# A change to a kernel

A Trainium2 kernel in raw Bass. Each change is traced through the code before it is run; then its result is given, and at the end why.

## The inputs

From the reference program:

~~~python
D_MODEL = 2048
BATCH = 1
SEQ = 256
DEPTH = 2
GRID_W = 64
CTX_LEN = 256
HD = 64
H_A = 8
D_A = H_A * HD
H_B = 12
HKV_B = 4
D_B = H_B * HD
KV_B = HKV_B * HD
H_C = 6
NOPE_C = 128
ROPE_DIM = 64
QK_C = NOPE_C + ROPE_DIM
V_C = 128
D_C = H_C * V_C
Q_LORA = 768
KV_LORA = 512
D_MIX = D_A + D_B + D_C
N_IN = 3 * D_A + D_B + 2 * KV_B + Q_LORA + KV_LORA + ROPE_DIM + D_MIX
NA_ROWS = 8
NA_COLS = 16
SW_WINDOW = 128
SW_BLOCK = 128
Q_BLOCK = 128
ROPE_BASE = 10000.0
ADA_SCALE = 0.5
EPS = 1e-6
NEG_INF = -1e30
DEPTH_2 = 1
N_META = 16
POOL_WIDTH = D_MODEL
POOL_WINDOWS = (2, 4, 8, 16)
N_POOL_GROUPS = len(POOL_WINDOWS)
POOL_GROUP = POOL_WIDTH // N_POOL_GROUPS
CONV_WIDTH = D_MODEL
CONV_K = 3
N_BRANCHES = 2
FFN_HIDDEN = ((8 * D_MODEL // 3 + 255) // 256) * 256
IN_PROJ_WIDTH = POOL_WIDTH + 3 * CONV_WIDTH + N_BRANCHES * D_MODEL
_drawn_inputs = setup_inputs
def setup_inputs(seed=0):
    out = dict(first_inputs(seed))
    for name, value in second_inputs(seed + 1).items():
        if name != "x":
            out[name + "_2"] = value
    return out
def setup_inputs(seed=0):
    import zlib
    import numpy as np
    out = dict(_drawn_inputs(seed))
    spreads = {}
    factors = {'norm_w': 8.0,
     'b_ada': 8.0,
     'qn_a': 8.0,
     'kn_a': 8.0,
     'rpb_a': 8.0,
     'qn_b': 8.0,
     'kn_b': 8.0,
     'sink_b': 8.0,
     'qa_norm': 8.0,
     'kva_norm': 8.0,
     'w_qb': 3.327,
     'qn_c': 8.0,
     'kn_c': 8.0,
     'norm_mix_g_2': 2.993,
     'b_gate_2': 8.0,
     'pool_scale_2': 47.021,
     'norm_ffn_g_2': 20.173,
     'norm_final_g_2': 7.772}
    for name, (base, spread) in spreads.items():
        noise = np.random.default_rng([zlib.crc32(name.encode()), seed]).standard_normal(out[name].shape)
        drawn = base * np.exp(spread * noise) if base else spread * noise
        out[name] = __import__('jax').numpy.asarray(drawn.astype(out[name].dtype))
    for name, factor in factors.items():
        out[name] = (out[name] * factor).astype(out[name].dtype)
    return out
~~~

## The kernel

This version passes the check below. Parts that the changes do not touch are left out, as marked.

~~~python
import concourse.bass as bass
import numpy as np
from concourse import mybir
F32 = mybir.dt.float32
F32R = mybir.dt.float32r
ALU = mybir.AluOpType
ACT = mybir.ActivationFunctionType
AXX = mybir.AxisListType.X
P = 128
D = 2048
DT = D // P
L = 256
LC = 256
DEPTH = 2
# ... lines 15 to 21 left out
META = 16
N2 = META + L
FFN = 5632
FT = FFN // P
# ... lines 26 to 31 stand in the diff
NT = 33
T_QN, T_QR, T_KR, T_KN, T_VC = 0, 6, 10, 16, 22
T_COPY_C = (13, 14, 15, 28, 29, 30)
# ... lines 35 to 49 left out
class Mark:
    __slots__ = ("of", "v")
    def __init__(self, of, v):
        self.of, self.v = of, v
class Count:
    def __init__(self, prog, handle=None, step=1):
        self.prog, self.handle, self.step, self.v = prog, handle, step, 0
        prog.counts.append(self)
    def inc(self, ins):
        ins.then_inc(self.handle, self.step)
# ... lines 60 to 63 left out
class Prog:
    def __init__(self, nc):
        self.nc, self.counts, self.marks = nc, [], []
        self.turn = None
        self.start, self.stride = {}, {}
        self.body = 0
        self.nsem = 0
    def sem(self, name, step=1):
        self.nsem += 1
        return Count(self, self.nc.alloc_semaphore(name), step)
# ... lines 74 to 77 left out
    def wait(self, eng, *marks):
        best = {}
        for m in marks:
            if m is None:
                continue
            if isinstance(m, (list, tuple)):
                for x in m:
                    if x is not None and (x.of not in best or best[x.of] < x.v):
                        best[x.of] = x.v
            elif m.of not in best or best[m.of] < m.v:
                best[m.of] = m.v
        for of, v in best.items():
            eng.wait_ge(of.handle, self.value(of, v))
    def repeat(self, n, body):
        if n <= 3:
            for i in range(n):
                body(i)
            return
        assert self.turn is None
        body(0)
        start = {c: c.v for c in self.counts}
        body(1)
        after = {c: c.v for c in self.counts}
        self.marks = []
        with self.nc.Fori(2, n) as turn:
            self.turn, self.start = turn, start
            self.stride = {c: after[c] - start[c] for c in self.counts}
            self.body = 1
            body(turn)
        self.turn, self.body = None, 0
        for c in self.counts:
            assert c.v - after[c] == self.stride[c]
            c.v += (n - 3) * self.stride[c]
        for m in self.marks:
            m.v += (n - 3) * self.stride[m.of]
        self.marks = []
def host_chunks():
    out = []
    def stage(name, layer, kt, groups, mt):
        kpc = CH // (mt * P)
        for cols in groups:
            for k0 in range(0, kt, kpc):
                out.append((name, layer, k0, min(kpc, kt - k0), cols))
    def span(a, n):
# ... lines 122 to 127 stand in the diff
    qb_cols = [(qb + h * HD, qb + h * HD + HD) for h in B_ORDER]
    z_cols = [(z, z + 512)] + [(z + 512 + h * HD, z + 512 + h * HD + HD) for h in B_ORDER] + [
        (z + 1280, z + 2048)]
    def grouped(cols):
        flat = [c for a, b in cols for c in range(a, b, HD)]
        return [[(c, c + HD) for c in flat[i:i + 8]] for i in range(0, len(flat), 8)]
    for l in range(DEPTH):
        stage("w_in", l, DT, grouped(z_cols), 4)
# ... lines 136 to 141 stand in the diff
        flat = [x for a, b in c for x in range(a, b, HD)]
        stage("w_qb", l, 6, [[(x, x + HD) for x in flat[i:i + 6]] for i in range(0, 18, 6)], 3)
        c = [(h * 256, h * 256 + NOPE) for h in range(H_C)]
# ... lines 145 to 150 stand in the diff
    for j in range(4):
        for part in (2, 3, 1):
            stage("w_in_2", None, DT, span(part * D + j * 512, 512), 4)
# ... lines 154 to 162 left out
def build(nc, stream, xT, metaT, const_d, param_d, sel_d, rpb_d, z_d, x_d, out_d, dbg=None):
    pr = Prog(nc)
    wait, value = pr.wait, pr.value
    SP, AC, VE, PO, PE = nc.sync, nc.scalar, nc.vector, nc.gpsimd, nc.tensor
# ... lines 167 to 173 stand in the diff
    def dve(ins):
        return dve_n.inc(ins)
    def pool(ins):
        return pool_n.inc(ins)
    def pe(ins):
        return pe_n.inc(ins)
# ... lines 180 to 189 left out
    def own(name, shape, dt=F32):
# ... lines 191 to 196 left out
    cond4 = own("cond4", [P, DT, 4], F32R)
    wq8 = own("wq8", [P, 8])
    nsink = own("nsink", [P, H_B])
    stat = own("stat", [P, 4, 4])
    raw = own("raw", [P, RING, CH])
    whi = own("whi", [P, RING, CH], F32R)
    wlo = own("wlo", [P, RING, CH], F32R)
    block = region(153600)
    HB = 16 * 512 * 4
    HH = sb("hi", [P, DT, 512], F32R, block)
    HL = sb("lo", [P, DT, 512], F32R, block + HB)
    T = sb("T", [P, NT, 512], F32, block + 2 * HB)
    tmp_at = block + 2 * HB + NT * 2048
    TMP = sb("tmp", [P, 10, 512], F32, tmp_at)
    arow = sb("arow", [4, 512], F32, tmp_at)
# ... lines 212 to 215 left out
    NB = DT * N2 * 4
    PH = sb("pooled_hi", [P, DT, N2], F32R, block)
    PL = sb("pooled_lo", [P, DT, N2], F32R, block + NB)
# ... lines 219 to 230 left out
    RES = sb("res", [P, DT, N2], F32, res_at)
    T2 = sb("tmp2", [P, 8, N2 + 16], F32, block + 3 * NB)
    T3 = sb("tmp3", [P, 4, N2], F32, t3_at)
    T4 = sb("tmp4", [P, 4, N2], F32, hn_at)
    CV = sb("cv", [P, 4, N2 + 2], F32, block + 5 * NB)
    PS = nc.alloc_psum_tensor("ps", [P, 8, 512], F32)
    def C(name, rows=P):
        a, b = CONST[name]
        return const[0:rows, a:b]
    def Pm(name, i, n=1):
        a = PARAM[name][0] + i
        return param[:, a:a + n]
    ident = C("ident")
    def load(q, eng, out, in_):
        return load_n[q].inc(eng.dma_start(out, in_))
    def store(q, eng, out, in_):
        return store_n[q].inc(eng.dma_start(out, in_))
# ... lines 248 to 254 stand in the diff
        wait(SP, raw_free[s])
        landed = raw_n[s].inc(SP.dma_start(raw[:, s, 0:width], stream[value(chunk, chunk.v)][:, 0:width]))
        chunk.v += 1
        wait(AC, landed, hl_free[s])
        rounded = act(AC.activation(whi[:, s, 0:width], raw[:, s, 0:width], ACT.Copy))
        wait(VE, rounded, landed, hl_free[s])
        split = dve(VE.tensor_tensor(wlo[:, s, 0:width], raw[:, s, 0:width],
                                     whi[:, s, 0:width].bitcast(F32), ALU.subtract))
        raw_free[s] = split
# ... lines 264 to 291 stand in the diff
                        PE.matmul(o, wh, hi[:, k, 0:n], start=(k == 0), stop=False)
# ... lines 293 to 313 stand in the diff
    silu_c = act(AC.activation(cond[:, :, :].rearrange("p a b -> p (a b)"), param[:, a0:a0 + 2 * DT], ACT.Silu))
    wait(AC, silu_c)
    chi = act(AC.activation(cond4[:, :, 0:2], cond[:, :, :], ACT.Copy))
    wait(VE, chi)
    cond_ready = dve(VE.tensor_tensor(cond4[:, :, 2:4], cond[:, :, :], cond4[:, :, 0:2].bitcast(F32),
                                      ALU.subtract))
    s0 = PARAM["sink"][0]
    for l in range(DEPTH):
        for j, (name, scale) in enumerate((("qn_a", HD ** -0.5), ("qn_b", HD ** -0.5),
                                           ("qn_n", QK_C ** -0.5), ("qn_r", QK_C ** -0.5))):
            consts_ready = dve(VE.tensor_scalar(wq8[:, 4 * l + j:4 * l + j + 1], Pm(name, l), float(scale),
                                                None, ALU.mult))
# ... lines 326 to 364 stand in the diff
        i = r[0] % n
        r[0] += 1
        return i, r
    def root(src, dst, marks, n, mean_scale=1.0):
        wait(AC, *marks)
# ... lines 370 to 372 left out
        return dve(VE.reciprocal(dst, dst)), r
    def layer(l, x_tiles, x_ready):
        last = l == DEPTH - 1
# ... lines 376 to 455 stand in the diff
        jobs = [(T_QA + t, "pair", t, nq) for t in range(4)]
        jobs += [(T_KA + t, "pair", 4 + t, 512) for t in range(4)]
        jobs += [(T_QB + t, "pair", 8 + t, nq) for t in range(6)]
# ... lines 459 to 463 left out
        wait(PO, all_done)
# ... lines 465 to 483 left out
        done = fan_in(jobs, 34, lhs1, 7)
        rr, _ = root(PS[0:34, 7, :], TMP[0:34, 4, :], [done], 512)
        weights = {T_QA: (wq8[:, 4 * l:4 * l + 1], 4), T_KA: (Pm("kn_a", l), 4),
                   T_QB: (wq8[:, 4 * l + 1:4 * l + 2], 6), T_KB: (Pm("kn_b", l), 2)}
        def spread(n, tile, lhs, rhs, wgt, cols, free, rows=slice(0, P), src=None):
# ... lines 489 to 497 left out
        free = [None] * 4
        normed = {}
        for n, (tile, kind, t, cols) in enumerate(jobs):
# ... lines 501 to 510 left out
        def rope(tiles, marks, tmp=(6, 7)):
# ... lines 512 to 514 left out
            for n, tile in enumerate(tiles):
                b, i = n % 4, n % 2
                wait(PE, free[b], marks[tile])
# ... lines 518 to 521 left out
                wait(PO, m)
# ... lines 523 to 530 left out
        def turn_values(t0, nf, marks):
            wait(PE, marks)
            flat = T[:, t0:t0 + nf, :].rearrange("p a b -> p (a b)")
            for t in range(4):
                for f in range(nf):
                    at = (t * nf + f) * P
                    mm = PE.transpose(PS[:, at // 512, at % 512:at % 512 + P],
# ... lines 538 to 550 left out
        wait(SP, everything())
# ... lines 552 to 558 left out
        for t in range(2):
            wait(VE, Mark(load_n[2 + t], load_n[2 + t].v))
            masked.append(dve(VE.tensor_tensor(bias[t][:, :, :], bias[t][:, :, :],
                                               C("cols").unsqueeze(1).to_broadcast([P, 4 * H_A, 64]), ALU.add)))
        wait(VE, everything())
        wait(AC, everything())
        wait(PE, everything(), masked)
        wait(PO, everything(), *z_stored)
        ns = dve(VE.tensor_scalar(nsink[:, :], param[:, s0 + H_B * l:s0 + H_B * (l + 1)], -1.0, None, ALU.mult))
        wait(VE, ns)
        wait(AC, ns)
# ... lines 570 to 576 stand in the diff
                mm = PE.matmul(PS[:, b, c0:c0 + cn], lt, rt_, start=(j == 0), stop=(j == len(terms) - 1),
                               skip_group_check=True)
            scored = pe(mm)
            i = u % 4
            wait(VE, scored, state["stat"][i])
            S = PS[:, b, 0:nk]
            mx = dve(VE.tensor_reduce(stat[:, i, 0:1], S, AXX, ALU.max, negate=True))
            if sinks is not None:
                wait(VE, mx)
                mx = dve(VE.tensor_tensor(stat[:, i, 0:1], stat[:, i, 0:1], sinks[0], ALU.min))
            wait(AC, mx, state["P"][b], state["stat"][i])
# ... lines 588 to 605 stand in the diff
            for kt in range(nk // P):
                mm = PE.transpose(PS[:, tb, kt * P:(kt + 1) * P], TMP[:, b, kt * P:(kt + 1) * P], ident)
            m = pe(mm)
            state["P"][b] = m
            src = PS[:, tb, 0:nk].rearrange("p (a b) -> p a b", b=P)
            dst = pt[:, :, q0:q0 + P]
# ... lines 612 to 621 left out
        PT = {(0, False): PTL, (0, True): PTC, (1, False): pt_up,
              (1, True): TMP[:, 3, :].rearrange("p (k q) -> p k q", q=256)}
        def halves_apart(i, tile):
            wait(AC, state["last_s"][i % 2])
            a = act(AC.activation(q_up[:, i % 2, 0:nq], T[:, tile, 0:nq], ACT.Copy, scale=C("halves")[:, 1:2]))
            wait(AC, a)
            state["q"] = act(AC.activation(T[:, tile, 0:nq], T[:, tile, 0:nq], ACT.Copy,
                                           scale=C("halves")[:, 0:1]))
            return state["q"]
        def y_tile(idx, turn, heads, score_terms, v_of, v_rows, y_index, sinks_of, zbuf):
            zi = load(zbuf + 2, PO, TMP[:, zbuf, 0:nq], z_d[y_index][:, 0:nq])
            zin = [zi]
            us = [(h, 2 * c + j) for c in range(streams) for h in range(heads) for j in range(2)]
            pt_marks = {}
            def after(u, h, qt, b, pn):
                ctx_ = qt >= 2
                pt_marks[(h, qt)] = turned(u, b, pn, 256 if ctx_ else 512, PT[(h, ctx_)], P * (qt % 2),
                                           state["PT"][ctx_])
                if qt % 2 == 0 or h < heads - 1:
                    return
                wait(PE, list(pt_marks.values()))
                if not ctx_:
                    wait(PE, state["O"])
                c0 = 256 * ctx_
                kts = [2, 3] if ctx_ else [0, 1, 2, 3]
                for n, kt in enumerate(kts):
                    for hh in range(heads):
                        mm = PE.matmul(PS[v_rows(hh), 5, c0:c0 + 256], v_of(hh, kt), PT[(hh, ctx_)][:, n, :],
                                       start=(n == 0), stop=(n == len(kts) - 1))
# ... lines 651 to 657 stand in the diff
                state["O"] = y1
                state["zfree"][zbuf] = y1
                wait(AC, y1)
                y2 = act(AC.activation(HH[:, y_index, 0:nq], TMP[:, 4, 0:nq], ACT.Copy))
                wait(VE, y2)
                state["y"] = dve(VE.tensor_tensor(HL[:, y_index, 0:nq], TMP[:, 4, 0:nq],
                                                  HH[:, y_index, 0:nq].bitcast(F32), ALU.subtract))
# ... lines 665 to 682 stand in the diff
        q_apart = [halves_apart(0, q_tiles[0])]
        def next_queries(n):
# ... lines 685 to 687 left out
        for i in range(4):
            next_queries(i)
            def terms(h, qt, i=i):
                q = (q_up[:, i % 2, :] if h else T[:, T_QA + i, :])[:, P * qt:P * qt + P]
                if qt >= 2:
                    return [(q, T[:, T_KA + i, 256:512], 0, 256)]
                return [(q, T[:, T_KA + i, :], 0, 512),
                        (C("rev"), bias[qt][:, 2 * i + h::H_A, :], 0, 256)]
            def v_of(h, kt, i=i):
                return T[:, T_VA + kt, P * i + 64 * h:P * i + 64 * h + 64]
            zb = 6 + i % 2
            wait(PO, state["zfree"][zb])
            y_tile(i, None, 2, terms, v_of, half, i, None, zb)
            state["last_s"][i % 2] = state["scored"]
        for i in range(6):
            kvt = i // 3
            next_queries(4 + i)
            def terms(h, qt, i=i, kvt=kvt):
                q = (q_up[:, i % 2, :] if h else T[:, T_QB + i, :])[:, P * qt:P * qt + P]
# ... lines 707 to 712 left out
            def v_of(h, kt, kvt=kvt):
                c = 256 * kt + P * kvt + 64 * h
                return vflat[:, c:c + 64]
            def sinks_of(h, i=i):
                c = s0 + H_B * l + 2 * i + h
                return nsink[:, 2 * i + h:2 * i + h + 1], param[:, c:c + 1]
            zb = 6 + i % 2
            wait(PO, state["zfree"][zb])
# ... lines 721 to 736 stand in the diff
                wait(VE, done)
                marks = []
                for m in range(mt):
                    dst = T[:, t0 + mt * g + m, 0:n]
                    if m % 2:
                        marks.append(act(AC.activation(dst, PS[:, bank0 + m, 0:n], ACT.Copy)))
                    else:
                        marks.append(dve(VE.tensor_copy(dst, PS[:, bank0 + m, 0:n])))
                return marks
# ... lines 746 to 761 stand in the diff
            a = CONST[kind][0]
            if kind == "nope":
# ... lines 764 to 767 left out
        done = fan_in(jobs, 12, lhs2, 7)
        rr, _ = root(PS[0:12, 7, :], TMP[0:12, 4, :], [done], 512)
# ... lines 770 to 772 left out
        free = [None] * 4
        n = 0
        marks = {T_KPE: kp}
# ... lines 776 to 787 left out
        wait(PE, everything())
        wait(VE, roped[T_KPE])
        free = [None] * 4
# ... lines 791 to 796 left out
        for e in (PE, VE, AC, PO):
            wait(e, everything())
# ... lines 799 to 803 left out
        for h_ in range(6):
            def terms(h, qt, h_=h_):
                q = slice(P * qt, P * qt + P)
                k = slice(256, 512) if qt >= 2 else slice(0, 512)
                n = 256 if qt >= 2 else 512
                return [(T[:, T_QN + h_, q], T[:, T_KN + h_, k], 0, n),
                        (T[:, T_COPY_C[h_], q], T[:, T_KR + h_ // 2, k], 0, n)]
            def v_of(h, kt, h_=h_):
                c = 768 * kt + P * h_
                return vcf[:, c:c + P]
            zb = 6 + h_ % 2
            wait(PO, state["zfree"][zb])
            y_tile(h_, None, 1, terms, v_of, lambda h: slice(0, P), 10 + h_, None, zb)
        drain()
        wait(PO, everything())
        if l == 0:
            xo = [load(5, PO, T[:, 16:32, :], xT)]
        else:
            xo = [load(5, PO, T[:, 16:32, :], x_d)]
            meta_in = load(6, PO, RES[:, :, 0:META], metaT)
        set_free[0] = set_free[1] = everything()
        for e in (AC, VE, PO):
            wait(e, everything())
        x_new = []
        sq = {"free": [None, None], "acc": None, "n": 0}
        def out_evac(g, bank0, done):
            marks = []
            wait(VE, done, xo)
            for m in range(4):
                k = 4 * g + m
                for s in range(streams):
                    c = slice(256 * s, 256 * s + 256)
                    dst = RES[:, k, META:] if last else T[:, k, c]
                    v = dve(VE.scalar_tensor_tensor(dst, PS[:, bank0 + m, c],
                                                    ada[:, A0 + 2 * DT + k, s:s + 1], T[:, 16 + k, c],
                                                    ALU.mult, ALU.add))
                marks.append(v)
                x_new.append(v)
# ... lines 842 to 854 stand in the diff
        return x_new
    def square_add(src, n, ready, first, sq, bufs=None, acc=None):
        bufs = bufs or [TMP[:, 8, :], TMP[:, 9, :]]
        acc = acc if acc is not None else TMP[:, 5, :]
        if first:
            wait(AC, ready, sq.get("start"))
# ... lines 861 to 865 left out
        wait(AC, ready, sq["free"][i])
        a = act(AC.activation(bufs[i][:, 0:n], src, ACT.Square))
        wait(PO, a, sq["acc"])
        sq["acc"] = sq["free"][i] = pool(PO.tensor_tensor(acc[:, 0:n], acc[:, 0:n], bufs[i][:, 0:n], ALU.add))
    def square_sum(src, n, ready):
        sq = {"free": [None, None], "acc": None, "n": 0}
        for k in range(DT):
# ... lines 873 to 881 stand in the diff
    return pr
def second(pr, env, x_new):
    nc = pr.nc
    wait = pr.wait
    SP, AC, VE, PO, PE = nc.sync, nc.scalar, nc.vector, nc.gpsimd, nc.tensor
    (act, dve, pool, pe, gemm, flush, C, Pm, PS, RES, NH, NL, PH, PL, CHI, CLO, YA, G4, FH, FL, T2, T3, T4, CV,
     set_free, square_add, ring, param, act_n, dve_n, pe_n, pool_n, store, out_d, root) = (
# ... lines 889 to 891 left out
    everything = lambda: [Mark(x, x.v) for x in (act_n, dve_n, pe_n, pool_n)]
    norm_tmp = [T2[:, j, 0:N] for j in range(4)]
    last_tmp = [T4[:, j, :] for j in range(4)]
    def sync_all():
        for e in (AC, VE, PO, PE):
            wait(e, everything())
    def norm(acc, wname, hi, lo, hi_free=None, out=None, tmp=norm_tmp):
        ACC, RSTD = tmp[:2]
        wait(PE, acc, *set_free)
        msq = pe(PE.matmul(PS[:, 7, 0:N], C("mean").to_broadcast([P, P]), ACC, start=True, stop=True))
# ... lines 902 to 914 stand in the diff
            wait(AC, m, hi_free)
# ... lines 916 to 923 stand in the diff
    sq = {"free": [None, None], "acc": None, "n": 0}
# ... lines 925 to 940 stand in the diff
            wait(AC, uf["free"][m % 2])
            u = act(AC.activation(T2[:, base, 16:16 + N], PS[:, bank0 + m, 0:N], ACT.Copy))
            free = u
            src, step, prev = base, 1, u
            wait(VE, uf["free"][m % 2])
            while step < w:
                dst = base + 1 + (src - base) % 2
                wait(VE, prev)
                prev = dve(VE.tensor_tensor(T2[:, dst, 16:16 + N], T2[:, src, 16:16 + N],
                                            T2[:, src, 16 - step:16 + N - step], ALU.add))
                src, step = dst, step * 2
# ... lines 952 to 955 left out
            for t in range(w - 1):
                prev = dve(VE.scalar_tensor_tensor(T2[:, q, 16 + t:17 + t], T2[:, src, 16 + t:17 + t],
# ... lines 958 to 968 left out
    def ya_evac(gp):
        def evac(g, bank0, done):
# ... lines 971 to 980 left out
    for m in range(4):
        zero = dve(VE.memset(CV[:, m, 0:2], 0.0))
    cf = {"conv": None, "gc": [None] * 4, "cv": [None] * 4}
    conv_ready = []
    def gc_evac(g, bank0, done):
        wait(AC, done, zero, cf["conv"])
# ... lines 987 to 996 left out
        free = v
        return [free]
    def gb_evac(j):
        def evac(g, bank0, done):
            wait(VE, done, *cf["cv"])
            for m in range(4):
                k = 4 * j + m
                Y = T3[:, m % 2, 0:N]
                wait(VE, cf.get(("y", m % 2)))
# ... lines 1006 to 1028 left out
    def ga_evac(j):
        def evac(g, bank0, done):
            wait(AC, done)
            for m in range(4):
                k = 4 * j + m
                i = 2 + m % 2
                wait(AC, cf.get(("s", m % 2)))
# ... lines 1036 to 1041 left out
    def gbr_evac(j):
        def evac(g, bank0, done):
# ... lines 1044 to 1050 left out
    def mix_evac(j):
        def evac(g, bank0, done):
            wait(VE, done, gt["gr"], gt["ya"])
            for m in range(4):
                k = 4 * j + m
                Y = T3[:, m % 2, 0:N]
                wait(VE, cf.get(("y", m % 2)))
# ... lines 1058 to 1075 left out
    def add_evac(sq, tmp):
        def evac(g, bank0, done):
# ... lines 1078 to 1083 left out
        return evac
    sync_all()
    sq = {"free": [None, None], "acc": None, "n": 0}
# ... lines 1087 to 1096 stand in the diff
            a = act(AC.activation(T3[:, 2 + m, 0:N], PS[:, bank0 + m, 0:N], ACT.Silu))
            wait(VE, a, ff["y"][m])
            Y = T3[:, m, 0:N]
            v = dve(VE.tensor_tensor(Y, T3[:, 2 + m, 0:N], PS[:, bank0 + 2 + m, 0:N], ALU.mult))
# ... lines 1101 to 1108 left out
    gemm(FT // 2, DT, 4, N, NH, NL, ffn_evac, hn)
    flush()
    sq = {"free": [None, None], "acc": None, "n": 0, "start": Mark(pe_n, pe_n.v)}
# ... lines 1112 to 1120 stand in the diff
def constants():
    c = np.zeros((P, NCONST), np.float32)
    def put(name, v):
# ... lines 1124 to 1173 left out
    put("sum4", np.tile(np.eye(2, dtype=np.float32), (2, 1)))
# ... lines 1175 to 1179 left out
def pack(inputs):
# ... lines 1181 to 1185 left out
    for n, (name, layer, k0, nk, cols) in enumerate(entries):
# ... lines 1187 to 1190 left out
        width = sum(b - a for a, b in cols)
        dst = stream[n, :, :nk * width].reshape(P, nk, width)
# ... lines 1193 to 1231 left out
    z_d = nc.dram_tensor("z_scratch", (DT, P, 512), F32, kind="Internal").ap()
    x_d = nc.dram_tensor("x_scratch", (P, DT, 512), F32, kind="Internal").ap()
# ... lines 1234 to 1244 left out
~~~

## The check

Each version is built for the chip and then run in the instruction-level simulator with its race detector on. The run must end, and the outputs must be finite and agree with the reference within bounds. A version can fail by a data race, a semaphore race, a deadlock, NaN or inf, wrong values, a read of memory that it has not written, or a refusal by the build. The simulator fills memory that was never written with NaN and refuses most reads of bytes that still belong to an earlier tile. The race detector takes semaphore waits and drains, with what follows from them, as order. Queue order serves between TensorE's matmuls and transposes, except in the row-tile case below; on another engine it does not order a compute instruction's write after an earlier compute instruction's read, whatever the distance. It also counts as data races, when nothing orders them, two engines on one PSUM bank and 32-partition quadrant, reads included; two matmuls from different row tiles of one tiling mode into one bank and quadrant; and two Pool instructions in which different Q7 cores both read or both write the same 16 partitions, the cores being counted from each operand's start partition. A wait on an engine's compute instruction covers its earlier compute instructions. Most reads of SBUF or PSUM bytes last written under another tensor's name are refused, padding included.

## Change 1, to the kernel above

~~~diff
--- before.py
+++ after.py
@@ -26,6 +26,7 @@
 WINDOWS = (2, 4, 8, 16)
 EPS = 1e-6
 NEG = -1e30
+ADA_FIRST = 8
 CH = 1024
 RING = 4
 T_QA, T_QB, T_CQ, T_KA, T_VA, T_KB, T_VB, T_CKV, T_KPE = 0, 4, 10, 16, 20, 24, 26, 28, 32
@@ -122,6 +123,13 @@
         return [[(a + i, a + i + 512)] for i in range(0, n, 512)]
     for l in range(DEPTH):
         stage("w_ada", l, DT, span(0, 3 * D), 4)
+    conditioning = out[ADA_FIRST * 8:]
+    del out[ADA_FIRST * 8:]
+    def beside(n):
+        own = out[len(out) - n:]
+        del out[len(out) - n:]
+        for x in own:
+            out.extend([x, conditioning.pop(0)])
     qa, ka, va = 0, 512, 1024
     qb, kb, vb = 1536, 2304, 2560
     cq, ckv, kpe, z = 2816, 3584, 4096, 4160
@@ -136,6 +144,8 @@
         stage("w_in", l, DT, grouped([(qa, qa + 512)] + qb_cols + [(cq, cq + 768)]), 4)
         stage("w_in", l, DT, grouped([(ka, ka + 512), (va, va + 512), (kb, kb + 256),
                                       (vb, vb + 256), (ckv, ckv + 512)]), 4)
+        if l == 0:
+            beside(3 * 4 * 8)
         stage("w_in", l, DT, [[(kpe, kpe + HD)] * 2], 1)
         c = [(h * QK_C, h * QK_C + NOPE) for h in range(H_C)]
         c += [(h * QK_C + NOPE, (h + 1) * QK_C) for h in range(H_C)]
@@ -145,6 +155,9 @@
         c += [(h * 256 + NOPE, h * 256 + 256) for h in range(H_C)]
         stage("w_kvb", l, 4, [c[i:i + 4] for i in range(0, 12, 4)], 4)
         stage("w_out", l, DT, span(0, D), 4)
+        if l == 0:
+            beside(4 * 8)
+            assert not conditioning
     stage("w_in_2", None, DT, span(0, D), 4)
     for g in range(4):
         stage("pool_w_2", g, 4, span(0, 512), 4)
@@ -167,7 +180,7 @@
     act_n, dve_n, pool_n, pe_n = (pr.sem(n) for n in ("act_n", "dve_n", "pool_n", "pe_n"))
     raw_n = [pr.sem(f"raw_n{i}", 16) for i in range(RING)]
     load_n = [pr.sem(f"load_n{i}", 16) for i in range(10)]
-    store_n = [pr.sem(f"store_n{i}", 16) for i in range(4)]
+    store_n = [pr.sem(f"store_n{i}", 16) for i in range(7)]
     chunk = Count(pr)
     def act(ins):
         return act_n.inc(ins)
@@ -248,7 +261,7 @@
     table_in = [load(0, PO, const[:, :], const_d), load(0, PO, param[:, :], param_d)][-1]
     raw_free = [None] * RING
     hl_free = [None] * RING
-    st = {"pos": 0, "set": 0}
+    st = {"pos": 0, "set": 0, "ahead": []}
     def next_weights(width):
         s = st["pos"] % RING
         st["pos"] += 1
@@ -264,28 +277,42 @@
         return s, split
     set_free = [[], []]
     pend = []
-    def flush(turn_shift=0):
+    def flush():
         while pend:
             fn, g, bank0, done = pend.pop(0)
             set_free[bank0 // 4] = fn(g, bank0, done)
     def next_set():
         st["set"] ^= 1
         return 4 * (st["set"] ^ 1)
-    def gemm(groups, kt, mt, n, hi, lo, evac, ready=None):
+    def ahead(n, width):
+        for _ in range(n):
+            st["ahead"].append(next_weights(width))
+    def weights(width):
+        return st["ahead"].pop(0) if st["ahead"] else next_weights(width)
+    def gemm(groups, kt, mt, n, hi, lo, evac, ready=None, beside=None):
         kpc = CH // (mt * P)
         nch = -(-kt // kpc)
-        def one(g, u, first):
-            bank0 = next_set()
+        def one(g, first):
+            if beside is not None:
+                for _ in range(2 - len(st["ahead"])):
+                    st["ahead"].append(next_weights(CH))
+                flush()
+                st["set"] = 1
+                bank0 = 0
+            else:
+                bank0 = next_set()
+            free = set_free[bank0 // 4]
             for c in range(nch):
                 ks = list(range(c * kpc, min(kt, (c + 1) * kpc)))
-                s, split = next_weights(len(ks) * mt * P)
-                if c == 0:
-                    wait(PE, set_free[bank0 // 4])
+                s, split = weights(len(ks) * mt * P)
+                made = [ready(k) if callable(ready) else ready[k] for k in ks] if first and ready else []
                 wait(PE, split)
                 for j, k in enumerate(ks):
-                    if first and ready is not None:
-                        wait(PE, ready[k])
+                    if made:
+                        wait(PE, made[j])
                     for m in range(mt):
+                        if k == 0 and (m == 0 or len(free) == 4):
+                            wait(PE, free[m] if len(free) == 4 else free)
                         o = PS[:, bank0 + m, 0:n]
                         w0 = (j * mt + m) * P
                         wh, wl = whi[:, s, w0:w0 + P], wlo[:, s, w0:w0 + P]
@@ -293,21 +320,23 @@
                         PE.matmul(o, wh, lo[:, k, 0:n], start=False, stop=False)
                         mm = PE.matmul(o, wl, hi[:, k, 0:n], start=False, stop=(k == kt - 1))
                 hl_free[s] = done = pe(mm)
-                if c == min(RING - 1, nch - 1):
+                if beside is not None:
+                    beside(g, c)
+                elif c == min(RING - 1, nch - 1):
                     flush()
             pend.append((evac, g, bank0, done))
         def turn(i):
             if pr.body:
                 pend[:] = [(evac, 2 * (i - 1) + 1, pend[0][2], pend[0][3])]
             for u in range(2):
-                one(2 * i + u, u, pr.body == 0 and isinstance(i, int) and i == 0 and u == 0)
+                one(2 * i + u, pr.body == 0 and i == 0 and u == 0)
         if groups % 2 == 0 and groups > 4:
             assert 2 * nch % RING == 0
             pr.repeat(groups // 2, turn)
             pend[:] = [(evac, groups - 1, pend[0][2], pend[0][3])]
         else:
             for g in range(groups):
-                one(g, g, g == 0)
+                one(g, g == 0)
     wait(AC, table_in)
     wait(VE, table_in)
     a0 = PARAM["cond"][0]
@@ -326,39 +355,55 @@
     ada_last = {}
     ada_g = ada[:, :, :].rearrange("p (g m) s -> p g m s", m=4)
     b_ada_g = Pm("b_ada", 0, 2 * 48).rearrange("p (g m) -> p g m", m=4)
-    def ada_evac(g, bank0, done):
+    def ada_evac(g, bank, done, into):
         wait(AC, done, ada_last.get("turned"))
-        row = act(AC.activation(arow[:, :], PS[0:4, bank0, :], ACT.Copy))
+        row = act(AC.activation(arow[:, :], PS[0:4, bank, :], ACT.Copy))
         wait(PE, row, ada_last.get("added"))
         for m in range(4):
-            mm = PE.matmul(PS[:, bank0 + 1, 2 * m:2 * m + 2], arow[:, m * P:(m + 1) * P], C("sum4", 4),
+            mm = PE.matmul(PS[:, into, 2 * m:2 * m + 2], arow[:, m * P:(m + 1) * P], C("sum4", 4),
                            start=True, stop=True)
         ada_last["turned"] = turned = pe(mm)
         wait(VE, turned)
         for s in range(2):
-            added = dve(VE.tensor_tensor(ada_g[:, g, :, s], PS[:, bank0 + 1, s:8:2], b_ada_g[:, g, :], ALU.add))
+            added = dve(VE.tensor_tensor(ada_g[:, g, :, s], PS[:, into, s:8:2], b_ada_g[:, g, :], ALU.add))
         ada_last["added"] = added
-        return [row, added]
+        return row
+    ada_pend = []
+    ada_free = [None, None]
+    def ada_flush():
+        while ada_pend:
+            g, b, done = ada_pend.pop(0)
+            ada_free[b] = ada_evac(g, 4 + b, done, 6)
+    def ada_chunk(g, c, b):
+        s, split = weights(CH)
+        wait(PE, split, cond_ready)
+        if c == 0:
+            wait(PE, ada_free[b])
+        for j in range(2):
+            k = 2 * c + j
+            o = PS[0:4, 4 + b, :]
+            PE.matmul(o, cond4[:, k, :], whi[:, s, j * 512:(j + 1) * 512], start=(k == 0), stop=False)
+            mm = PE.matmul(o, cond4[:, k, :], wlo[:, s, j * 512:(j + 1) * 512], start=False,
+                           stop=(k == DT - 1))
+        hl_free[s] = done = pe(mm)
+        return done
     def ada_turn(i):
         if pr.body:
-            pend[:] = [(ada_evac, 2 * (i - 1) + 1, pend[0][2], pend[0][3])]
+            ada_pend[:] = [(2 * (i - 1) + 1, 1, ada_pend[0][2])]
         for u in range(2):
-            bank0 = next_set()
             for c in range(8):
-                s, split = next_weights(CH)
-                if c == 0:
-                    wait(PE, set_free[bank0 // 4], cond_ready)
-                wait(PE, split)
-                for j in range(2):
-                    k = 2 * c + j
-                    o = PS[0:4, bank0, :]
-                    PE.matmul(o, cond4[:, k, :], whi[:, s, j * 512:(j + 1) * 512], start=(k == 0), stop=False)
-                    mm = PE.matmul(o, cond4[:, k, :], wlo[:, s, j * 512:(j + 1) * 512], start=False,
-                                   stop=(k == DT - 1))
-                hl_free[s] = done = pe(mm)
+                done = ada_chunk(2 * i + u, c, u)
                 if c == RING - 1:
-                    flush()
-            pend.append((ada_evac, 2 * i + u, bank0, done))
+                    ada_flush()
+            ada_pend.append((2 * i + u, u, done))
+    def ada_beside(first):
+        def step(g, c):
+            done = ada_chunk(first + g, c, g % 2)
+            if c == 1:
+                ada_flush()
+            if c == 7:
+                ada_pend.append((first + g, g % 2, done))
+        return step
     ring = {}
     def slot(name, n):
         r = ring.setdefault(name, [0, [None] * n])
@@ -376,80 +421,79 @@
         nq = L if last else L + LC
         streams = 1 if last else 2
         A0 = 48 * l
-        wait(VE, ada_last["added"], ring.get("amul_free"))
+        wait(VE, Mark(dve_n, dve_n.v), ring.get("amul_free"))
         for s in range(2):
             nw = param[:, PARAM["norm_w"][0] + DT * l:PARAM["norm_w"][0] + DT * (l + 1)]
             am = dve(VE.scalar_tensor_tensor(amul[:, :, s], ada[:, A0 + DT:A0 + 2 * DT, s], 1.0, nw,
                                              ALU.add, ALU.mult))
         wait(VE, am)
-        wait(AC, am, ada_last["added"])
-        if l == 0:
-            acc = square_sum(lambda k: T[:, k, :], 512, x_ready)
-        else:
-            acc = ring["acc"]
+        wait(AC, am)
+        acc = ring["acc"]
         wait(PE, acc, *set_free)
         msq = pe(PE.matmul(PS[:, 7, :], C("mean").to_broadcast([P, P]), TMP[:, 5, :], start=True, stop=True))
         rstd, rt = root(PS[:, 7, :], TMP[:, 4, :], [msq], 512)
         set_free[1] = [rt]
-        h_ready = []
-        free = [[None] * 2 for _ in range(2)]
-        wait(VE, rstd, x_ready[0])
-        wait(AC, ring.get("y_free"))
-        for k in range(DT):
+        hs = {"free": [[None] * 2 for _ in range(2)], "last": None}
+        wait(VE, rstd)
+        def make_h(k):
             i = k % 2
-            wait(VE, free[0][i], x_ready[k])
+            if k == 0:
+                wait(AC, ring.get("y_free"))
+            wait(VE, hs["free"][0][i], x_ready[k])
             for s in range(2):
                 c = slice(256 * s, 256 * s + 256)
                 m1 = dve(VE.scalar_tensor_tensor(TMP[:, 6 + i, c], x_tiles(k)[:, c], amul[:, k, s:s + 1],
                                                  TMP[:, 4, c], ALU.mult, ALU.mult))
-            wait(AC, m1, free[1][i])
+            wait(AC, m1, hs["free"][1][i])
             for s in range(2):
                 c = slice(256 * s, 256 * s + 256)
                 m2 = act(AC.activation(TMP[:, 8 + i, c], TMP[:, 6 + i, c], ACT.Identity,
                                        bias=ada[:, A0 + k, s:s + 1]))
-            free[0][i] = m2
+            hs["free"][0][i] = m2
             wait(AC, m2)
             m3 = act(AC.activation(HH[:, k, :], TMP[:, 8 + i, :], ACT.Copy))
             wait(VE, m3)
             m4 = dve(VE.tensor_tensor(HL[:, k, :], TMP[:, 8 + i, :], HH[:, k, :].bitcast(F32), ALU.subtract))
-            free[1][i] = m4
-            h_ready.append(m4)
-        ring["amul_free"] = m1
-        if l > 0:
-            x_kept = [ring["x_stored"]]
-        else:
-            x_kept = [m1]
-        zr = {"free": [None, None]}
+            hs["free"][1][i] = hs["last"] = m4
+            ring["amul_free"] = m1
+            return m4
+        x_kept = ring.get("x_stored")
+        zr = {"free": [None] * 4}
         def z_evac(g, bank0, done):
-            wait(AC, done)
+            wait(AC, done, hs["last"])
+            out = []
             for m in range(4):
-                i = m % 2
-                wait(AC, zr["free"][i])
-                a = act(AC.activation(TMP[:, 6 + i, 0:nq], PS[:, bank0 + m, 0:nq], ACT.Silu))
-                wait(PO, a)
-                zr["free"][i] = store(i, PO, z_d[4 * g + m][:, 0:nq], TMP[:, 6 + i, 0:nq])
-            return [a]
+                wait(AC, zr["free"][m])
+                out.append(act(AC.activation(TMP[:, 6 + m, 0:nq], PS[:, bank0 + m, 0:nq], ACT.Silu)))
+                wait(PO, out[m])
+                zr["free"][m] = store(m, PO, z_d[4 * g + m][:, 0:nq], TMP[:, 6 + m, 0:nq])
+            return out
         def to_T(t0, n):
             def evac(g, bank0, done):
                 wait(AC, done, x_kept)
                 wait(VE, done, x_kept)
+                out = []
                 for m in range(4):
                     dst = T[:, t0 + 4 * g + m, 0:n]
                     if m % 2:
-                        a = act(AC.activation(dst, PS[:, bank0 + m, 0:n], ACT.Copy))
+                        out.append(act(AC.activation(dst, PS[:, bank0 + m, 0:n], ACT.Copy)))
                     else:
-                        v = dve(VE.tensor_copy(dst, PS[:, bank0 + m, 0:n]))
-                return [a, v]
+                        out.append(dve(VE.tensor_copy(dst, PS[:, bank0 + m, 0:n])))
+                return out
             return evac
-        wait(AC, m4, m1)
-        gemm(4, DT, 4, nq, HH, HL, z_evac, h_ready)
-        gemm(4, DT, 4, nq, HH, HL, to_T(T_QA, nq))
-        gemm(4, DT, 4, 512, HH, HL, to_T(T_KA, 512))
+        beside = [None] * 3 if last else [ada_beside(ADA_FIRST + 4 * j) for j in range(3)]
+        gemm(4, DT, 4, nq, HH, HL, z_evac, make_h, beside[0])
+        gemm(4, DT, 4, nq, HH, HL, to_T(T_QA, nq), None, beside[1])
+        gemm(4, DT, 4, 512, HH, HL, to_T(T_KA, 512), None, beside[2])
+        if not last:
+            flush()
+            ada_flush()
         def kpe_evac(g, bank0, done):
             wait(AC, done)
             return [act(AC.activation(T[:, T_KPE, :], PS[:, bank0, :], ACT.Copy))]
         gemm(1, DT, 1, 512, HH, HL, kpe_evac)
         z_stored = list(zr["free"])
+        ahead(3, 2 * 3 * P)
         flush()
         proj = [set_free[0], set_free[1]]
         everything = lambda: [Mark(x, x.v) for x in (act_n, dve_n, pe_n, pool_n)]
@@ -570,7 +614,13 @@
         state = {"S": [None] * 3, "P": [None] * 3, "PT": [None, None], "T": [None] * 2, "O": None,
                  "z": None, "stat": [None] * 4, "y": None, "copy": {}, "n": 0, "t": 0, "last_s": [None] * 2}
         queue = []
-        def unit(u, terms, nk, sinks, turn):
+        def later(due, fn):
+            queue.append((due, fn))
+        def run_due(u):
+            while any(due <= u for due, _ in queue):
+                n = min(n for n, (due, _) in enumerate(queue) if due == min(d for d, _ in queue))
+                queue.pop(n)[1]()
+        def unit(u, terms, nk, sinks):
             b = u % 3
             wait(PE, state["S"][b])
             for j, (lt, rt_, c0, cn) in enumerate(terms):
@@ -588,18 +638,22 @@
             ex = act(AC.activation(TMP[:, b, 0:nk], S, ACT.Exp, bias=stat[:, i, 0:1],
                                    accum_out=stat[:, i, 1:2]))
             state["S"][b] = ex
+            state["stat"][i] = ex
             if sinks is not None:
                 ex = act(AC.activation(stat[:, i, 3:4], sinks[1], ACT.Exp, bias=stat[:, i, 0:1]))
-                wait(VE, ex)
+                state["stat"][i] = ex
+            return b, ex
+        def normalise(u, b, nk, ex, sinks):
+            i = u % 4
+            wait(VE, ex)
+            if sinks is not None:
                 sm = dve(VE.tensor_tensor(stat[:, i, 1:2], stat[:, i, 1:2], stat[:, i, 3:4], ALU.add))
                 wait(VE, sm)
-            else:
-                wait(VE, ex)
             rc = dve(VE.reciprocal(stat[:, i, 2:3], stat[:, i, 1:2]))
             wait(VE, rc)
             pn = dve(VE.tensor_scalar(TMP[:, b, 0:nk], TMP[:, b, 0:nk], stat[:, i, 2:3], None, ALU.mult))
             state["stat"][i] = pn
-            return b, pn
+            return pn
         def turned(u, b, pn, nk, pt, q0, pt_free):
             tb = 3 + u % 2
             wait(PE, pn, state["T"][u % 2])
@@ -651,7 +705,7 @@
                 o_done = pe(mm)
                 state["PT"][ctx_] = o_done
                 if (h, qt) == us[-1]:
-                    finish(o_done)
+                    later(u + 3, lambda: finish(o_done))
             def finish(o_done):
                 wait(VE, o_done, zin, state["y"])
                 y1 = dve(VE.tensor_tensor(TMP[:, 4, 0:nq], PS[:, 5, 0:nq], TMP[:, zbuf, 0:nq], ALU.mult))
@@ -665,18 +719,18 @@
             for h, qt in us:
                 u = state["n"]
                 state["n"] += 1
-                b, pn = unit(u, score_terms(h, qt), 256 if qt >= 2 else 512,
-                             sinks_of(h) if sinks_of else None, turn)
+                nk = 256 if qt >= 2 else 512
+                sinks = sinks_of(h) if sinks_of else None
+                b, ex = unit(u, score_terms(h, qt), nk, sinks)
                 state["scored"] = Mark(pe_n, pe_n.v)
-                queue.append((after, (u, h, qt, b, pn)))
-                if len(queue) > 2:
-                    fn, args = queue.pop(0)
-                    fn(*args)
+                marks = {}
+                later(u + 1, lambda u=u, b=b, nk=nk, ex=ex, sinks=sinks, marks=marks:
+                      marks.update(pn=normalise(u, b, nk, ex, sinks)))
+                later(u + 2, lambda u=u, h=h, qt=qt, b=b, marks=marks: after(u, h, qt, b, marks["pn"]))
+                run_due(u)
         state["zfree"] = {6: None, 7: None}
         def drain():
-            while queue:
-                fn, args = queue.pop(0)
-                fn(*args)
+            run_due(1 << 30)
         def half(h):
             return slice(64 * (h % 2), 64 * (h % 2) + 64)
         q_tiles = [T_QA + i for i in range(4)] + [T_QB + i for i in range(6)]
@@ -721,16 +775,13 @@
             y_tile(i, None, 2, terms, v_of, half, 4 + i, sinks_of, zb)
             state["last_s"][i % 2] = state["scored"]
         drain()
-        def split_into(t0, n, cols, dst0):
-            out = []
-            wait(AC, everything())
-            wait(VE, everything())
-            for i in range(n):
-                a = act(AC.activation(HH[:, dst0 + i, 0:cols], T[:, t0 + i, 0:cols], ACT.Copy))
+        def split_of(t0, cols):
+            def make(k):
+                a = act(AC.activation(HH[:, 10 + k, 0:cols], T[:, t0 + k, 0:cols], ACT.Copy))
                 wait(VE, a)
-                out.append(dve(VE.tensor_tensor(HL[:, dst0 + i, 0:cols], T[:, t0 + i, 0:cols],
-                                                HH[:, dst0 + i, 0:cols].bitcast(F32), ALU.subtract)))
-            return out
+                return dve(VE.tensor_tensor(HL[:, 10 + k, 0:cols], T[:, t0 + k, 0:cols],
+                                            HH[:, 10 + k, 0:cols].bitcast(F32), ALU.subtract))
+            return make
         def evac_c(t0, mt, n):
             def evac(g, bank0, done):
                 wait(AC, done)
@@ -746,16 +797,19 @@
             return evac
         wait(PO, everything())
         sel_in = load(1, PO, sel[:, :, :], sel_d)
-        cq_ready = split_into(T_CQ, 6, nq, 10)
+        wait(AC, everything())
+        wait(VE, everything())
         set_free[0] = set_free[1] = everything()
-        gemm(3, 6, 3, nq, HH[:, 10:16, :], HL[:, 10:16, :], evac_c(0, 3, nq), cq_ready)
+        gemm(3, 6, 3, nq, HH[:, 10:16, :], HL[:, 10:16, :], evac_c(0, 3, nq), split_of(T_CQ, nq))
         flush()
-        ckv_ready = split_into(T_CKV, 4, 512, 10)
-        gemm(3, 4, 4, 512, HH[:, 10:14, :], HL[:, 10:14, :], evac_c(T_KN, 4, 512), ckv_ready)
+        wait(AC, everything())
+        wait(VE, everything())
+        gemm(3, 4, 4, 512, HH[:, 10:14, :], HL[:, 10:14, :], evac_c(T_KN, 4, 512), split_of(T_CKV, 512))
         flush()
         wait(AC, everything())
         wait(PE, everything())
         wait(VE, everything())
+        ahead(RING, CH)
         jobs = [(T_KN + h, "nope", 6 + h, 512) for h in range(6)] + [(T_KPE, "kpe", 0, 512)]
         jobs += [(T_QN + h, "nope", h, nq) for h in range(6)] + [(T_QR + t, "rope", t, nq) for t in range(3)]
         def lhs2(kind, t):
@@ -842,13 +896,15 @@
                 if not last:
                     square_add(T[:, k, :], 512, v, k == 0, sq)
             return marks
-        gemm(4, DT, 4, nq, HH, HL, out_evac, [state["y"]] * DT)
+        gemm(4, DT, 4, nq, HH, HL, out_evac, [state["y"]] * DT, None if last else ada_beside(20))
+        ahead(RING, CH)
         flush()
+        ada_flush()
         if last:
             ring["meta"] = meta_in
             return x_new
         wait(PO, *x_new)
-        ring["x_stored"] = store(2, PO, x_d, T[:, 0:16, :])
+        ring["x_stored"] = store(4, PO, x_d, T[:, 0:16, :])
         wait(PO, ring["x_stored"])
         ring["acc"] = sq["acc"]
         ring["y_free"] = Mark(pe_n, pe_n.v)
@@ -873,9 +929,11 @@
             square_add(src(k), n, ready[k], k == 0, sq)
         return sq["acc"]
     x_in = load(7, PO, T[:, 0:16, :], xT)
-    pr.repeat(12, ada_turn)
-    pend[:] = [(ada_evac, 23, pend[0][2], pend[0][3])]
-    flush()
+    ring["acc"] = square_sum(lambda k: T[:, k, :], 512, [x_in] * DT)
+    pr.repeat(ADA_FIRST // 2, ada_turn)
+    ada_pend[:] = [(ADA_FIRST - 1, 1, ada_pend[0][2])]
+    ahead(RING, CH)
+    ada_flush()
     new = layer(0, lambda k: T[:, k, :], [x_in] * DT)
     new = layer(1, lambda k: T[:, k, :], new)
     second(pr, locals(), new)
@@ -902,13 +960,12 @@
         rstd, rt = root(PS[:, 7, 0:N], RSTD, [msq], N)
         set_free[1] = [rt]
         wait(VE, rstd)
-        ready, free = [], [None, None]
-        for k in range(DT):
+        free = [None, None]
+        def make(k):
             i = k % 2
             if out is not None:
-                ready.append(dve(VE.scalar_tensor_tensor(out[:, k, :], RES[:, k, :], Pm(wname, k), RSTD,
-                                                         ALU.mult, ALU.mult)))
-                continue
+                return dve(VE.scalar_tensor_tensor(out[:, k, :], RES[:, k, :], Pm(wname, k), RSTD,
+                                                   ALU.mult, ALU.mult))
             wait(VE, free[i])
             m = dve(VE.scalar_tensor_tensor(T2[:, 4 + i, 0:N], RES[:, k, :], Pm(wname, k), RSTD,
                                             ALU.mult, ALU.mult))
@@ -916,8 +973,10 @@
             a = act(AC.activation(hi[:, k, :], T2[:, 4 + i, 0:N], ACT.Copy))
             wait(VE, a, hi_free)
             free[i] = dve(VE.tensor_tensor(lo[:, k, :], T2[:, 4 + i, 0:N], hi[:, k, :].bitcast(F32), ALU.subtract))
-            ready.append(free[i])
-        return ready
+            made["last"] = free[i]
+            return free[i]
+        return make
+    made = {}
     sync_all()
     wait(AC, ring["meta"])
     wait(VE, ring["meta"])
@@ -925,16 +984,16 @@
     for k in range(DT):
         square_add(RES[:, k, :], N, None, k == 0, sq, norm_tmp[2:], norm_tmp[0])
     hn = norm(sq["acc"], "norm_mix", NH, NL)
-    sync_all()
-    zero = None
-    for j in range(8):
-        zero = dve(VE.memset(T2[:, j, 0:16], 0.0))
     pooled = []
     uf = {"free": [[], []]}
     def u_evac(g, bank0, done):
         w = WINDOWS[g]
         free = []
-        wait(AC, done, zero)
+        if g == 0:
+            wait(VE, made["last"])
+            for j in range(8):
+                uf["zero"] = dve(VE.memset(T2[:, j, 0:16], 0.0))
+        wait(AC, done, uf["zero"])
         for m in range(4):
             k = 4 * g + m
             base = 4 * (m % 2)
@@ -1087,10 +1146,9 @@
     gemm(4, DT, 4, N, PH, PL, add_evac(sq, norm_tmp), mixed)
     flush()
     hn = norm(sq["acc"], "norm_ffn", NH, NL, Mark(pe_n, pe_n.v))
-    sync_all()
     ff = {"s": [None] * 2, "y": [None] * 2, "last": None}
     def ffn_evac(g, bank0, done):
-        wait(AC, done)
+        wait(AC, done, made["last"])
         wait(VE, done)
         for m in range(2):
             wait(AC, ff["s"][m])
@@ -1112,9 +1170,11 @@
     wait(AC, sq["start"])
     gemm(4, FT, 4, N, FH, FL, add_evac(sq, last_tmp), [ff["y"][1]] * FT)
     flush()
-    norm(sq["acc"], "norm_final", None, None, out=RES, tmp=last_tmp)
+    final = norm(sq["acc"], "norm_final", None, None, out=RES, tmp=last_tmp)
+    for k in range(DT):
+        final(k)
     wait(SP, *everything())
-    o = store(3, SP, out_d, RES[:, :, META:])
+    o = store(5, SP, out_d, RES[:, :, META:])
     wait(SP, o)
     for e in (AC, VE, PO, PE):
         wait(e, o)
~~~

### Trace

1. The hunks, in order.
 - Constants and `host_chunks`: `ADA_FIRST`; 128 conditioning chunks are interleaved behind the layer 0 projections and `w_out`.
 - `build`: `store_n` grows from 4 to 7.
 - `gemm`: prefetch through `ahead`, lazy `ready`, per-bank waits on `free[m]`, and a `beside` mode (main work in banks 0 to 3, conditioning in 4 and 5, its turn in 6).
 - ada code: its own pending list and free marks.
 - `layer` head: `make_h` is called inside the first gemm; z stores use TMP 6 to 9; `x_kept` changes.
 - Attention: `later`/`run_due` with due numbers; `normalise` split from `unit`; `finish` moved to `u + 3`.
 - Low-rank part: `split_of` made lazy.
 - Output gemm: runs with `ada_beside(20)`; the x store moves to semaphore 4.
 - Main: eight groups of ada first, the square sum before them.
 - `second`: lazy norm, removed `sync_all()` calls, a moved memset.

2. Does the stream order match consumption? w_ada gives 24 groups of 8 chunks, 192 in all; 64 stay in front and 128 are taken out. The two `beside` calls consume 3·4·8 = 96 and 32, total 128, so the assert holds. Layer 0 fetches `ahead(4)`: main0, ada0, main1, ada1. The gemm takes main0, `ada_chunk` ada0, and so on. Later groups prefetch two. The w_qb prefetch is 768 wide, equal to its chunk width. The order agrees.

3. Are the first eight ada groups enough for `make_h`? It reads columns `A0 + k` (groups 0 to 3) and, through amul, `A0 + DT` onward (groups 4 to 7). Gates are groups 8 to 11, made beside z and first read by `out_evac`. This closes.

4. `everything()` also has length 4, so `free[m]` then means a single engine's mark rather than a bank's. Is a bank left unguarded? In the w_qb gemm PE waits `made[0]`, a DVE mark made after `wait(VE, everything())`, before any matmul. In the output gemm PE waits `state["y"]`, the last DVE mark, and the ACT mark at m = 0. Both engines that read PSUM are covered.

5. Conditioning banks: `kpe` in layer 0 lands in bank 4, with `set_free[1]` still holding the old `rt`. Bank 4 was last read by `row`, and `ada_evac` has `wait(PE, row, ...)` before its turn matmul, so PE is already behind it. Bank 6, read by `added`, is next written by the layer 1 z gemm, behind `made[0]`, a DVE mark later than `added`. Nothing is open there.

6. Layer 0 has `x_kept = None`. Could `to_T` overwrite T[0:16] while x is read? `done` is a PE mark after all sixteen `m4` waits, and each `m4` follows its `m1`. The wait on `done` closes it. Similarly `z_evac` waits `hs["last"]` before writing TMP 6 to 9. Who waits for stores 2 and 3 before TMP 8 and 9 are reused depends partly on left-out lines, so no finding rests on it.

7. Attention buffers, unit u. `turned(u-3)` runs at u-1 and sets `state["P"][b]` before `unit(u)` uses it. `normalise(u-4)` runs at u-3, before the stat slot u%4 is reused. The sink exponential is waited in `normalise`. These hold.

8. Bank 5: is `state["O"]` current when the next tile writes it? With two units per tile, a tile ending at u has `finish` at u+3. The next tile's PV matmuls run in `after(u+2)`, due at u+4. The O wait sees the new mark.

9. Is `state["zfree"][zb]` current when the next user of the same z buffer waits on it? The lines are `wait(PO, state["zfree"][zb])`, then in `y_tile` `zi = load(zbuf + 2, PO, TMP[:, zbuf, 0:nq], ...)`. The mark is set only in `finish`: `state["zfree"][zbuf] = y1`.
 - Four units per tile (A and B tiles with two heads, or layer 0 C tiles with two streams): tile i-2 ends at unit 4i-5 and its finish is due at 4i-2. The last `run_due` before tile i is 4i-1, so the mark is present.
 - Layer 1, C tiles: `last` gives `streams = 1`, and `y_tile(h_, None, 1, ...)` has one head, so `us = [(0,0),(0,1)]`, two units.

10. Running layer 1 C by hand, with units counted from 0 after `drain()`. Tile 0 uses buffer 6 and units 0 and 1. `after(1)` is due at 3 and then queues `finish` due at 1 + 3 = 4. Tile 1 uses buffer 7 and units 2 and 3; `run_due(3)` executes `after(1)` but leaves `finish` of tile 0 queued. Tile 2 uses buffer 6 again. Its `wait(PO, state["zfree"][6])` still finds an entry older than tile 0, because `finish` of tile 0 runs only in `run_due(4)`, after tile 2 has issued its load. The earlier version called `finish` straight from `after(1)`, which its queue rule ran during unit 3, so the mark was there.

11. Does anything else order that load? `load` only issues `dma_start` and increments. Between tiles 0 and 2 PO has only tile 1's `wait(PO, state["zfree"][zb])`, on the older mark of buffer 7, and tile 1's load. Load z[12] into TMP[:, 6] is therefore unordered with load z[10] into the same bytes, and with the DVE read of TMP[:, zbuf] in tile 0's `y1`, which is emitted later and of the loads waits only for its own `zin`. The Trainium skill (DMA page) says that two DMAs, even on one queue, are not ordered without a wait on the completion semaphore. Tiles 3 and 1 collide on buffer 7 in the same way, as do 4 with 2 and 5 with 3.

12. The two loads also share `load_n[8]`, so `zin` of tile 0 could be met by increments of the second load. That is a semaphore race from the same cause. The overlapping write comes before the second load's increment.

13. `second`: the memset in `u_evac` waits `made["last"]`, set for k = 15 before the first flush in group 1. `ffn_evac` waits the new `made["last"]`, also set before its first flush. The final norm calls all sixteen k explicitly. No fault is found here.

14. Ranking: the stale `zfree` in layer 1's C tiles is fixed in the emitted program and holds on every schedule: a DMA writes TMP 6 with no order against the previous DMA and the DVE read. Wrong values and a semaphore race are consequences or companions met no earlier. The forecast is a data race.

Verdict before the run: it fails with a data race (chance of passing: 4 in 100).

### Result

The version failed with a data race.

~~~text
RaceCondition: Single-core race (core 0)
WRITE(sb_tmp_64) without proper synchronization with prior op WRITE(sb_tmp_64) that updates load_n8 to 224, but this WRITE only waited on load_n8 >= 208. Both are SDMA packets (numbered per (queue, engine) ring, over the whole run, in the order their producers registered them): prior is packets on SWDGE queue 0 (qPoolDynamic) engines 0,1,2,3,4,5,6,7,8,9,10,11,12,13,14,15 (#67 on engine 0); current is packets on SWDGE queue 0 (qPoolDynamic) engines 0,1,2,3,4,5,6,7,8,9,10,11,12,13,14,15 (#69 on engine 0): same ring (engine 0), but no packet from #67 up to (not including) #69 carries DMB or WB, a [cut]
Prior Instruction I-18250 :  PL DMACopy wait:S[dve_n]>=1500 out=[dt.float32@sb_tmp_64_set+3072:[[5120, 128], [1, 256]]] in=[dt.float32@z_scratch_set+655360:[[512, 128], [1, 256]]] queue=qPoolDynamic mode=Copy oob_is_err=True cce_op=AluOpType.bypass single_packet=False ant_dge_precooked=False  update:S[load_n8]+=16
Current Instruction I-18324 :  PL DMACopy wait:S[dve_n]>=1500 out=[dt.float32@sb_tmp_64_set+3072:[[5120, 128], [1, 256]]] in=[dt.float32@z_scratch_set+786432:[[512, 128], [1, 256]]] queue=qPoolDynamic mode=Copy oob_is_err=True cce_op=AluOpType.bypass single_packet=False ant_dge_precooked=False  update:S[load_n8]+=16
~~~

## Trying a fix

Step 10 found it: I-18250 loads `z_d[10]` (offset 655360), I-18324 `z_d[12]` (786432), both to `TMP[:, 6]`; `load_n8 >= 208` predates tile 0's 224. Two-unit tiles need `finish` by u + 2. Keying the delay to `len(us)` leaves longer tiles at u + 3.

~~~diff
--- before.py
+++ after.py
@@ -706,5 +706,5 @@
                 state["PT"][ctx_] = o_done
                 if (h, qt) == us[-1]:
-                    later(u + 3, lambda: finish(o_done))
+                    later(u + (3 if len(us) > 2 else 2), lambda: finish(o_done))
             def finish(o_done):
                 wait(VE, o_done, zin, state["y"])
~~~

For a two-unit tile ending at u, `after` runs in `run_due(u + 2)` and `finish` now falls due in that same call, one unit before the buffer's next load. PO then waits for `y1`, which waited for `zin`, so both the bytes and the count on `load_n[8]` are ordered; buffer 7 follows likewise. No space or stream order changes. The remaining risk is a hidden fault in layer 1's output gemm or in `second`, whose printed waits appear complete. Chance of passing: 87 in 100.

The patched version passed the check.

The pass bears out that in layer 1's C tiles each load that reuses a buffer now follows the `y1` of the tile that used it before, and the check found no later fault; the patched version was not run on a chip. The patch cures the fault and gives up only the extra unit of delay before `finish` in those tiles. Calling `run_due(state["n"])` before the C loop's `wait(PO, state["zfree"][zb])` would be another place, untried.

## Why change 1 failed

The rule comes from the Trainium skill's DMA page: two DMAs on one queue are unordered without a wait on the completion semaphore. Here that order can reach the second load only through `y1`, which waited for `zin`, so `finish` has to be called before the next wait on the same buffer's `zfree` is emitted. On a chip z[12] could land before tile 0's `y1` reads z[10], giving wrong products. Before change 1 the same wait was safe, because `after` called `finish` at once, during unit 3.

The trace in hindsight. Steps 9 and 10 decided it. Step 9 is false in "Four units per tile (A and B tiles with two heads": in layer 0 those have two streams and two heads, eight units; four holds in layer 1. The mark is still in time. Step 5 is false in "Bank 6, read by `added`, is next written by the layer 1 z gemm": after the projections, layer 0's w_qb gemm takes banks 0, 4, 0 and writes bank 6 in its second group, behind the `everything()` waits. Step 6 left stores 2 and 3 partly to left-out lines; the patched version keeps that code and passes.

To carry over. When a change defers the callback that records a buffer's free mark, count, for the shortest tile, whether that callback runs before the next wait on the mark is emitted.
